# A change to a kernel

A Trainium2 kernel in Tile. Each change is traced through the code before it is run; then its result is given, and at the end why.

## The inputs

From the reference program:

~~~python
D_MODEL = 1024
BATCH = 1
SEQ = 2048
DEPTH = 1
BRANCH_WIDTH = D_MODEL // 2
N_BRANCH = 3
LN_EPS = 1e-5
RW_HEAD_DIM = 64
RW_HEADS = BRANCH_WIDTH // RW_HEAD_DIM
RW_DECAY_RANK = 64
RW_ICLR_RANK = 64
RW_GN_EPS = 64e-5
M2_HEAD_DIM = 64
M2_HEADS = BRANCH_WIDTH // M2_HEAD_DIM
M2_GROUPS = 2
M2_STATE = 128
M2_CONV = 4
M2_CHUNK = 128
M2_EPS = 1e-5
GLA_HEADS = 4
GLA_KEY_DIM = BRANCH_WIDTH // 2
GLA_VAL_DIM = BRANCH_WIDTH
GLA_GATE_RANK = 16
GLA_GATE_TAU = 16.0
GLA_CHUNK = 64
GLA_EPS = 1e-5
DEEPNORM_ALPHA = (2.0 * DEPTH) ** 0.25
DEEPNORM_BETA = (8.0 * DEPTH) ** -0.25
RW_SHIFT_WIDTH = 3 * BRANCH_WIDTH + RW_DECAY_RANK + RW_ICLR_RANK
M2_XBC_WIDTH = BRANCH_WIDTH + 2 * M2_GROUPS * M2_STATE
IN_SIZES = (RW_SHIFT_WIDTH, BRANCH_WIDTH,
            M2_XBC_WIDTH, M2_HEADS, BRANCH_WIDTH,
            GLA_KEY_DIM, GLA_KEY_DIM, GLA_VAL_DIM, GLA_GATE_RANK, BRANCH_WIDTH,
            N_BRANCH * D_MODEL)
IN_WIDTH = sum(IN_SIZES)
~~~

The reference program's inputs, by name, type and shape:

~~~text
x: float32 [1, 2048, 1024]
c: float32 [1, 1024]
ada_w: float32 [1, 1024, 3072]
ada_b: float32 [1, 3072]
w_in: float32 [1, 1024, 8344]
rw_mu: float32 [1, 1664]
rw_w0: float32 [1, 512]
rw_w_up: float32 [1, 64, 512]
rw_a0: float32 [1, 512]
rw_a_up: float32 [1, 64, 512]
rw_k_k: float32 [1, 512]
rw_k_a: float32 [1, 512]
rw_r_k: float32 [1, 8, 64]
rw_ln_g: float32 [1, 512]
rw_ln_b: float32 [1, 512]
m2_conv_w: float32 [1, 4, 1024]
m2_conv_b: float32 [1, 1024]
m2_dt_bias: float32 [1, 8]
m2_a_log: float32 [1, 8]
m2_d_skip: float32 [1, 8]
m2_norm_w: float32 [1, 512]
gla_gk_up: float32 [1, 16, 256]
gla_gk_b: float32 [1, 256]
gla_norm_w: float32 [1, 128]
w_branch: float32 [1, 3, 512, 1024]
w_out: float32 [1, 1024, 1024]
post_g: float32 [1, 1024]
post_b: float32 [1, 1024]
~~~

## The kernel

This version passes the check below. Parts that the changes do not touch are left out, as marked.

~~~python
from contextlib import contextmanager
import numpy as np
import concourse.bass as bass
from concourse import mybir
F32 = mybir.dt.float32
F32R = mybir.dt.float32r
U32 = mybir.dt.uint32
AF = mybir.ActivationFunctionType
ALU = mybir.AluOpType
PSUM = bass.MemoryType.PSUM
P = 128
SEQ = 2048
D = 1024
T = 512
NQ = SEQ // T
KD = D // P
ALPHA = 2.0 ** 0.25
CH = 64
NCH = T // CH
NU = 2
RW_C = float(np.exp(-0.5))
_V = {}
_n = 0
for _name, _cnt in (("mu", 13), ("w0", 4), ("a0", 4), ("k_k", 4), ("k_a", 4), ("r_k", 4),
                    ("ln_g", 4), ("ln_b", 4), ("cw", 32), ("cb", 8), ("dtb", 1), ("alog", 1),
                    ("dskip", 4), ("m2nw", 4), ("gkb", 2), ("glanw", 1), ("adab", 16), ("c", 8)):
    _V[_name] = _n
    _n += _cnt
NVEC = _n
_C = {}
_n = 0
for _name, _cnt in (("ident", P), ("gmask", P), ("causal", P), ("bones", P), ("one", 1),
                    ("eps5", 1), ("epsgn", 1), ("epskk", 1), ("expkk", 1), ("m24", 1),
                    ("scan64", T), ("scan128", T), ("ones", P)):
    _C[_name] = _n
    _n += _cnt
NCON = _n
def consts():
    a = np.zeros((P, NCON), np.float32)
    def put(name, v):
        v = np.asarray(v, np.float32)
        a[:, _C[name]:_C[name] + v.shape[1]] = v
    i = np.arange(P)
    put("ident", np.eye(P))
    src, dst = i[:, None] % 64, i[None, :] % 64
    put("gmask", np.where(i[None, :] < 64, src < dst, src <= dst))
    put("causal", i[:, None] <= i[None, :])
    put("bones", i[:, None] // 64 == i[None, :] // 64)
    put("one", np.ones((P, 1)))
    put("ones", np.ones((P, P)))
    t = np.arange(T)
    put("scan64", np.broadcast_to(t % CH != 0, (P, T)))
    put("scan128", np.broadcast_to(t % P != 0, (P, T)))
    put("eps5", np.full((P, 1), 1e-5))
    put("epsgn", np.full((P, 1), 64e-5))
    put("epskk", np.full((P, 1), 1e-24 * 65536.0))
    put("expkk", np.full((P, 1), 0.5 * np.log(65536.0)))
# ... lines 58 to 62 left out
SBUF_TAGS = {
    "wr": (K2, 4), "wh": (K2, 4), "wl": (K2, 4), "hTh": (K2, KD), "hTl": (K2, KD),
    "ar": (K4, 4), "bk": (K4, 4), "A": (K4, 8), "Tt": (K4, 2), "iN": (K4, 1), "iU": (K4, 1), "ld": (K4, 1),
    "v": (K2, 4), "k": (K2, 2), "y": (K2, 2), "G": (520, 1),
    "r": (K2, 1), "d": (K2, 1), "GI": (K2, 1), "ta": (K2, 1), "sq": (K2, 1), "kn": (K2, 1), "th": (K2, 1),
    "wm": (K2, 1), "sgo": (K2, 1), "p2": (K2, 1), "iX": (256, 1), "ysq": (K2, 1),
    "cA": (K2, 1), "cB": (K2, 1), "wn": (K2, 1), "SV": (K2, 2), "bt": (256, 2), "st": (K2, 2), "hs": (128, 6),
}
PSUM_TAGS = {"mm": 2, "pA": 1, "pB": 1, "pC": 1, "pD": 2, "pE": 1}
DECAY, MIX, INV, POST, LATE, NEXT, STATS = 100, -100, 200, 200, 300, 80, 40
def sb(g, tag, shape, dt=F32):
    n, bufs = SBUF_TAGS[tag]
    size = 1
    for x in shape[1:]:
        size *= x
    assert size <= n, (tag, shape)
    t = g.sp.tile([P, n], dt, name=tag, tag=tag, bufs=bufs)[0:shape[0], 0:size]
    if len(shape) == 3:
        t = t.rearrange("p (a b) -> p a b", a=shape[1])
    elif len(shape) == 4:
        t = t.rearrange("p (a b c) -> p a b c", a=shape[1], b=shape[2])
    return t
def small(g, tag, shape, bufs=2):
    return g.sp.tile(list(shape), F32, name=tag, tag=tag, bufs=bufs)
def pt(g, tag, shape=(P, T)):
    t = g.pp.tile([P, T], F32, name=tag, tag=tag, bufs=PSUM_TAGS[tag])
    size = 1
    for x in shape[1:]:
        size *= x
    t = t[0:shape[0], 0:size]
    if len(shape) == 3:
        t = t.rearrange("p (a b) -> p a b", a=shape[1])
    elif len(shape) == 4:
        t = t.rearrange("p (a b c) -> p a b c", a=shape[1], b=shape[2])
    return t
@contextmanager
def later(g, n):
    with g.tc.high_priority(-n):
        yield
TILES = {}
_cols = []
def _tile(key, parts):
    TILES[key] = len(_cols)
    _cols.append(parts)
# ... lines 107 to 125 left out
NTILE = len(_cols)
def build(tc, A, out, dbg=None, nq=NQ, phases=("m", "r", "o")):
    nc = tc.nc
    g = Ctx()
    g.tc, g.nc, g.A, g.nq = tc, nc, A, nq
    dbg = dbg or {}
    dram = tc.dram_tile
    g.y_dram = [dbg[f"y{b}"] if f"y{b}" in dbg else dram([512, SEQ], F32, name=f"yd{b}") for b in range(3)]
    g.h_dram = dbg["h"] if "h" in dbg else dram([D, SEQ], F32, name="hd")
    g.acs_dram = dram([NQ, 8, T], F32, name="acsd")
    g.gate_dram = dram([1, D], F32, name="gated")
    g.gates_dram = dram([NQ, 24, P, T], F32, name="gatesd")
    with tc.tile_pool(name="base", bufs=1) as base, tc.tile_pool(name="sp", bufs=1) as sp, \
            tc.tile_pool(name="pp", bufs=1, space=PSUM) as pp:
        g.base, g.sp, g.pp = base, sp, pp
        vec = base.tile([P, NVEC], F32, name="vec")
        nc.sync.dma_start(vec, A["vec"])
        cs = base.tile([P, _C["scan64"]], F32, name="cs")
        nc.sync.dma_start(cs, A["con"][:, :_C["scan64"]])
        g.scan = base.tile([P, T], F32, name="scan")
        g.vec = vec
        g.v = lambda name, i=0: vec[:, _V[name] + i:_V[name] + i + 1]
        g.c = lambda name, n=1: cs[:, _C[name]:_C[name] + n]
        g.ident = g.c("ident", P)
        g.cmask = base.tile([P, P], U32, name="cmask")
        nc.vector.tensor_scalar(g.cmask, g.c("causal", P), 0.5, None, ALU.is_gt)
        g.ones = base.tile([P, P], F32R, name="onesr")
        ones = sb(g, "th", [P, P])
        nc.sync.dma_start(ones, A["con"][:, _C["ones"]:_C["ones"] + P])
        nc.scalar.copy(g.ones, ones)
        g.shift = base.tile([P, KD], F32, name="shift")
        g.scale1 = base.tile([P, KD], F32, name="scale1")
        g.csil = base.tile([P, KD], F32, name="csil")
        srcs = []
        g.planned, g.gated = [0] * NQ, [0] * NQ
        if "m" in phases:
            srcs += m_weights(g, nq)
        if "r" in phases:
            srcs += r_weights(g, nq)
        if "o" in phases:
            srcs += o_weights(g, nq)
        g.W = Weights(g, srcs, 3)
        g.early = None
        g.early_o = "o" in phases
        if "m" in phases:
            g.x0 = norm_x(g, 0)
        ada(g)
        if "m" in phases:
            phase_m(g, nq)
        if "r" in phases:
            phase_r(g, nq)
        if "o" in phases:
            phase_o(g, out, nq)
def ada_tile(g, k, n, tag):
    w = sb(g, tag, [P, D])
    g.nc.sync.dma_start(w, g.A["ada_w"].rearrange("(k p) n -> k p n", p=P)[k][:, n * D:(n + 1) * D])
    return w
def ada_sum(g, k, w, acc):
    c = g.csil[:, k:k + 1]
    if k == 0:
        g.nc.vector.tensor_scalar(acc, w, c, None, ALU.mult)
    else:
        g.nc.vector.scalar_tensor_tensor(acc, w, c, acc, ALU.mult, ALU.add)
def ada(g):
    nc = g.nc
    cv = g.vec[:, _V["c"]:_V["c"] + KD]
    th = small(g, "adath", [P, KD], 1)
    nc.scalar.activation(th, cv, AF.Tanh, scale=0.5)
    nc.vector.scalar_tensor_tensor(g.csil, th, 1.0, cv, ALU.add, ALU.mult)
    nc.vector.tensor_scalar(g.csil, g.csil, 0.5, None, ALU.mult)
    ab = g.vec[:, _V["adab"]:_V["adab"] + 16]
    acc = sb(g, "ar", [P, D])
    rows = [pt(g, tag, [1, T]) for tag in ("pB", "pC")]
    for k in range(KD):
        w = ada_tile(g, k, 0, "A")
        for i in range(2):
            nc.tensor.matmul(rows[i], g.csil[:, k:k + 1], w[:, i * T:(i + 1) * T], start=k == 0, stop=k == KD - 1)
        ada_sum(g, k, ada_tile(g, k, 1, "bk"), acc)
    row = sb(g, "ar", [1, D])
    for i in range(2):
        nc.scalar.copy(row[:, i * T:(i + 1) * T], rows[i])
    col = pt(g, "pD", [P, 2, KD])
    for i in range(KD):
        nc.tensor.matmul(col[:, 0, i:i + 1], row[:, i * P:(i + 1) * P], g.c("one")[0:1], start=True, stop=True)
    nc.vector.tensor_tensor(g.shift, col[:, 0], ab[:, 0:8], ALU.add)
    for i in range(KD):
        nc.tensor.matmul(col[:, 1, i:i + 1], acc[:, i * P:(i + 1) * P], g.c("one"), start=True, stop=True)
    nc.vector.scalar_tensor_tensor(g.scale1, col[:, 1], 1.0, ab[:, 8:16], ALU.add, ALU.add)
def ada_gate(g):
    nc = g.nc
    acc = sb(g, "iU", [P, D])
    for k in range(KD):
        ada_sum(g, k, ada_tile(g, k, 2, "A"), acc)
    gb = sb(g, "ld", [1, D])
    nc.sync.dma_start(gb, g.A["adabg"][None, :])
    for n in range(2):
        ns = slice(n * 512, (n + 1) * 512)
        ps = pt(g, "pB", [1, 512])
        nc.tensor.matmul(ps, g.c("one"), acc[:, ns], start=True, stop=True)
        nc.vector.scalar_tensor_tensor(gb[:, ns], ps, 1.0, gb[:, ns], ALU.add, ALU.add)
    nc.sync.dma_start(g.gate_dram, gb)
class Weights:
    def __init__(self, g, srcs, ahead):
        self.g, self.ahead = g, ahead
        self.srcs = [s[:, i:i + 512] for s in srcs for i in range(0, s.shape[1], 512)]
        self.i = 0
        self.ready = []
    def _fetch(self):
        g, nc = self.g, self.g.nc
        src = self.srcs[self.i]
        self.i += 1
        n = src.shape[1]
        hi, lo = sb(g, "wh", [P, n], F32R), sb(g, "wl", [P, n], F32R)
        load_split(g, src, hi, lo, "wr")
        self.ready.append((hi, lo))
    def fetch(self):
        while self.i < len(self.srcs) and len(self.ready) <= self.ahead:
            self._fetch()
    def next(self):
        self.fetch()
        return self.ready.pop(0)
def wtile(g, key):
    return g.A["w_in"][TILES[key]]
def proj(g, ps, hT):
    nc = g.nc
    hh, hl = hT
    for k in range(KD):
        if k % 4 == 0:
            wh, wl = g.W.next()
        a, b = (w[:, k % 4 * P:(k % 4 + 1) * P] for w in (wh, wl))
        nc.tensor.matmul(ps, a, hh[k], start=k == 0, stop=False)
        nc.tensor.matmul(ps, a, hl[k], start=False, stop=False)
        nc.tensor.matmul(ps, b, hh[k], start=False, stop=k == KD - 1)
def split2(g, src, hi, lo):
    g.nc.scalar.copy(hi, src)
    g.nc.vector.tensor_tensor(lo, src, hi, ALU.subtract)
def colsum(g, ps, x, tags, start, stop):
    hi, lo = (sb(g, tag, [P, T], F32R) for tag in tags)
    split2(g, x, hi, lo)
    g.nc.tensor.matmul(ps, g.ones, hi, start=start, stop=False)
    g.nc.tensor.matmul(ps, g.ones, lo, start=False, stop=stop)
def load_split(g, src, hi, lo, stage):
    raw = sb(g, stage, [P, src.shape[1]])
    g.nc.sync.dma_start(raw, src)
    split2(g, raw, hi, lo)
def load_hT(g, q, stage=("wr",)):
    hh, hl = [], []
    for k in range(KD):
        a, b = sb(g, "hTh", [P, T], F32R), sb(g, "hTl", [P, T], F32R)
        load_split(g, g.h_dram[k * P:(k + 1) * P, q * T:(q + 1) * T], a, b,
                   stage[k % len(stage)])
        hh.append(a)
        hl.append(b)
    return hh, hl
def norm_x(g, q):
    nc = g.nc
    xn = []
    for tb in range(T // P):
        x = sb(g, "A", [P, D])
        nc.sync.dma_start(x, g.A["x"][q * T + tb * P:q * T + (tb + 1) * P, :])
        st = small(g, "lnst", [P, 2, 6])
        for i in range(2):
            nc.vector.bn_stats(st[:, i], x[:, i * 512:(i + 1) * 512])
        mv = small(g, "lnmv", [P, 2])
        nc.vector.bn_aggr(mv, st)
        rs = small(g, "lnrs", [P, 2])
        nc.scalar.activation(rs[:, 0:1], mv[:, 1:2], AF.Ln, bias=g.c("eps5"))
        nc.scalar.activation(rs[:, 1:2], rs[:, 0:1], AF.Exp, scale=-0.5)
        nc.vector.tensor_scalar(x, x, mv[:, 0:1], rs[:, 1:2], ALU.subtract, ALU.mult)
        xn.append(x)
    return xn
def norm_hT(g, q, xn):
    nc = g.nc
    hh, hl = [], []
    for k in range(KD):
        p = pt(g, ("pA", "pE")[k % 2])
        for tb in range(T // P):
            nc.tensor.transpose(p[:, tb * P:(tb + 1) * P], xn[tb][:, k * P:(k + 1) * P], g.ident)
        h = sb(g, "k", [P, T])
        nc.scalar.activation(h, p, AF.Identity, scale=g.scale1[:, k:k + 1], bias=g.shift[:, k:k + 1])
        nc.sync.dma_start(g.h_dram[k * P:(k + 1) * P, q * T:(q + 1) * T], h)
        a, b = sb(g, "hTh", [P, T], F32R), sb(g, "hTl", [P, T], F32R)
# ... lines 308 to 311 left out
def mproj(g, hT):
    ps = pt(g, "mm")
    proj(g, ps, hT)
    return ps
# ... lines 316 to 324 left out
        for hp in range(2):
# ... lines 326 to 331 left out
def phase_m(g, nq):
    nc, base = g.nc, g.base
    m = Ctx()
    m.cw = base.tile([P, 40], F32, name="cwh")
    nc.vector.tensor_scalar(m.cw, g.vec[:, _V["cw"]:_V["cw"] + 40], 0.5, None, ALU.mult)
    m.nw = base.tile([P, 5], F32, name="nwh")
# ... lines 338 to 341 left out
    m.ahead = base.tile([8, 1], F32, name="ahead")
    nc.scalar.activation(m.ahead, g.v("alog")[0:8], AF.Exp)
    nc.vector.tensor_scalar(m.ahead, m.ahead, -1.0, None, ALU.mult)
    m.halo = base.tile([P, 8, 3], F32, name="halo")
    nc.vector.memset(m.halo, 0.0)
# ... lines 347 to 349 left out
        a = sb(g, "A", [P, 4, P])
        nc.gpsimd.memset(a, 0.0)
        m.att.append(a)
    m.state = [None, None]
    m.stbuf = [sb(g, "st", [P, 2, 4, 64]) for _ in range(2)]
    m.gstate = [None, None]
    for q in range(nq):
        m.hT = norm_hT(g, q, norm_x(g, q) if q else g.x0)
        ps = mproj(g, m.hT)
        m.gkd = sb(g, "wm", [48, T])
        nc.scalar.copy(m.gkd[32:48], ps[32:48])
        dt = sb(g, "d", [8, T])
        nc.scalar.activation(dt, ps[0:8], AF.Identity, bias=g.v("dtb")[0:8])
        with later(g, DECAY):
            m_decays(g, m, q, dt)
        xs0 = sb(g, "bk", [P, 2, T])
        bc0 = sb(g, "ar", [P, 2, T])
        m.vt = []
        for i, (n, o) in enumerate(((0, xs0[:, 0]), (1, xs0[:, 1]), (4, bc0[:, 0]), (6, bc0[:, 1]))):
# ... lines 369 to 373 left out
        xs1 = sb(g, "bk", [P, 2, T])
        bc1 = sb(g, "ar", [P, 2, T])
        for n, o in ((2, xs1[:, 0]), (3, xs1[:, 1]), (5, bc1[:, 0]), (7, bc1[:, 1])):
            conv(g, m, n, o)
        mamba_group(g, m, q, 1, xs1, bc1)
        gates_ahead(g, m, q, ("m", "g"))
        for hp in range(2):
            gla(g, m, q, hp)
def m_decays(g, m, q, dt):
    nc = g.nc
    e, u, ln = (sb(g, tag, [8, T]) for tag in ("GI", "ta", "kn"))
    nc.scalar.activation(e, dt, AF.Abs)
    nc.scalar.activation(e, e, AF.Exp, scale=-1.0)
    nc.vector.tensor_scalar(u, e, 1.0, None, ALU.add)
    nc.scalar.activation(ln, u, AF.Ln)
    nc.vector.scalar_tensor_tensor(u, u, -1.0, e, ALU.add, ALU.subtract)
    nc.scalar.activation(e, ln, AF.Exp, scale=-1.0)
    nc.vector.tensor_tensor(u, u, e, ALU.mult)
    nc.vector.tensor_tensor(ln, ln, u, ALU.subtract)
    nc.vector.scalar_tensor_tensor(dt, dt, 0.0, ln, ALU.max, ALU.add)
    nc.vector.tensor_scalar(u, dt, m.ahead, None, ALU.mult)
    acs = sb(g, "ysq", [8, T])
    nc.vector.tensor_tensor_scan(acs, g.scan[0:8], u, 0.0, ALU.mult, ALU.add)
    nc.sync.dma_start(g.acs_dram[q], acs)
    p = pt(g, "pD", [P, 4, 2, 8])
    for b in range(4):
        nc.tensor.transpose(p[:, b, 0], dt[:, b * P:(b + 1) * P], g.ident[0:8, 0:8])
        nc.tensor.transpose(p[:, b, 1], acs[:, b * P:(b + 1) * P], g.ident[0:8, 0:8])
    m.tok = small(g, "tok", [P, 4, 2, 8])
    nc.vector.tensor_copy(m.tok, p)
def conv(g, m, i, o):
    nc = g.nc
    ps = mproj(g, m.hT)
    R = sb(g, "G", [P, T + 3])
    nc.scalar.copy(R[:, 3:], ps)
    nc.scalar.activation(o, ps, AF.Identity, scale=m.cw[:, 24 + i:25 + i], bias=m.cw[:, 32 + i:33 + i])
    nc.vector.tensor_copy(R[:, 0:3], m.halo[:, i])
    nc.vector.tensor_copy(m.halo[:, i], R[:, T:T + 3])
    for j in range(3):
        nc.vector.scalar_tensor_tensor(o, R[:, j:j + T], m.cw[:, j * 8 + i:j * 8 + i + 1], o,
                                       ALU.mult, ALU.add)
    th = sb(g, "th", [P, T])
    nc.scalar.activation(th, o, AF.Tanh)
    nc.vector.scalar_tensor_tensor(o, th, 1.0, o, ALU.add, ALU.mult)
def silu2(g, m, o):
    ps = mproj(g, m.hT)
    th = sb(g, "th", [P, T])
    g.nc.scalar.activation(th, ps, AF.Tanh, scale=0.5)
    g.nc.vector.scalar_tensor_tensor(o, th, 1.0, ps, ALU.add, ALU.mult)
def mamba_group(g, m, q, gr, xs, bc):
    nc = g.nc
# ... lines 425 to 427 left out
    for i in range(2):
        for j in range(2):
            nc.sync.dma_start(ea[64 * j:64 * j + 64, i],
                              g.acs_dram[q, h0 + 2 * i + j].partition_broadcast(64))
    nc.scalar.activation(ea, ea, AF.Exp)
    tdt = m.tok[:, :, 0, h0:h0 + 4]
    tac = m.tok[:, :, 1, h0:h0 + 4]
    zg = sb(g, "ar", [P, 2, T])
# ... lines 436 to 453 left out
        sv = sb(g, "SV", [P, 2, 4, 64])
# ... lines 455 to 467 left out
        st = m.state[gr]
# ... lines 469 to 491 left out
    pm = pt(g, "pD")
# ... lines 493 to 496 left out
        sq = sb(g, "sq", [P, T])
# ... lines 498 to 500 left out
    nc.scalar.activation(iv, pm, AF.Ln, scale=0.25 / 256, bias=g.c("eps5"))
    nc.scalar.activation(iv, iv, AF.Exp, scale=-0.5)
# ... lines 503 to 506 left out
def gla_values(g, m):
    nc = g.nc
    pv = mproj(g, m.hT)
    vc = sb(g, "ld", [P, T])
    nc.scalar.copy(vc, pv)
    p = pt(g, "pB", [P, 4, P])
    for b in range(4):
        nc.tensor.transpose(p[:, b], vc[:, b * P:(b + 1) * P], g.ident)
    vt = sb(g, "v", [P, 4, P])
    nc.scalar.copy(vt, p)
    return vt
def gla(g, m, q, hp):
# ... lines 519 to 525 left out
    nc.scalar.activation(f(d1), pg, AF.Abs, bias=gb)
    nc.scalar.activation(d1, d1, AF.Exp, scale=-1.0)
    nc.scalar.activation(d1, d1, AF.Ln, bias=1.0)
# ... lines 529 to 533 left out
    nc.scalar.activation(E1, d1, AF.Exp, scale=tau)
    nc.scalar.activation(d1, d1, AF.Exp, scale=-tau)
    nc.scalar.activation(d2, d2, AF.Exp, scale=-tau)
    nc.scalar.activation(cs, cs, AF.Exp, scale=tau)
# ... lines 538 to 543 left out
    pq = mproj(g, m.hT)
# ... lines 545 to 560 left out
        js = slice(64 * j, 64 * j + 64)
# ... lines 562 to 565 left out
    S = []
# ... lines 567 to 580 left out
    for j in range(2):
        h = hp * 2 + j
        js = slice(64 * j, 64 * j + 64)
# ... lines 584 to 589 left out
        sq = sb(g, "sq", [P, T])
# ... lines 591 to 593 left out
        pm = pt(g, "pC")
        colsum(g, pm, sq, ("cB", "p2"), True, True)
        iv = sq
        nc.scalar.activation(iv, pm, AF.Ln, scale=1.0 / P, bias=g.c("eps5"))
        nc.scalar.activation(iv, iv, AF.Exp, scale=-0.5)
        nc.vector.tensor_tensor(o, o, iv, ALU.mult)
        nc.sync.dma_start(g.y_dram[2][h * P:(h + 1) * P, q * T:(q + 1) * T], o)
BORDER = (1, 2, 0)
HALF = 4
GATES = [(b, i) for i0 in range(0, KD, HALF) for b in BORDER for i in range(i0, i0 + HALF)]
AHEAD = {("r", "r0"): 1, ("r", "r1"): 1, ("r", "v0"): 1, ("r", "v1"): 1, ("r", "g0"): 1, ("r", "g1"): 1,
         ("r", "end"): 7, ("m", "e0"): 2}
def gate_keys(g, q, point):
    n = AHEAD.get(point, 0)
    at = g.planned[q]
    g.planned[q] += n
    return [("lg", b * 8 + i) for b, i in GATES[at:at + n]]
def gates_ahead(g, m, q, point):
    nc = g.nc
    for _ in range(AHEAD.get(point, 0)):
        ps = mproj(g, m.hT)
        t = sb(g, "th", [P, T])
        nc.scalar.activation(t, ps, AF.Tanh, scale=0.5)
        nc.sync.dma_start(g.gates_dram[q, g.gated[q]], t)
        g.gated[q] += 1
def r_weights(g, nq):
    keys = []
    for q in range(nq):
        keys.append("wdad")
        for u in range(4 // NU):
            hps = range(u * NU, (u + 1) * NU)
            last = u == 4 // NU - 1 and q == nq - 1
            for i, hp in enumerate(hps):
                for point, key in (("k", ("k", hp)), ("r", ("r", hp))):
                    keys += gate_keys(g, q, ("r", point + str(i))) + [key]
            for i, hp in enumerate(hps):
                for point, key in (("v", ("v", hp)), ("g", ("rg", hp))):
                    keys += gate_keys(g, q, ("r", point + str(i))) + [key]
# ... lines 632 to 634 left out
def phase_r(g, nq):
# ... lines 636 to 639 left out
    m.up = sb(g, "cA", [P, 512], F32R), sb(g, "cB", [P, 512], F32R)
    load_split(g, g.A["rw_up"], *m.up, "sq")
    def vop(name, n, out, mul, add):
        t = base.tile([P, n], F32, name=out)
        nc.vector.tensor_scalar(t, v[:, _V[name]:_V[name] + n], mul, add, ALU.mult, ALU.add)
        return t
# ... lines 646 to 649 left out
    m.kab = vop("k_a", 4, "kab", -0.5, 1.0)
    m.lng = vop("ln_g", 4, "lngh", 0.5, 0.0)
    m.lnb = vop("ln_b", 4, "lnbh", 0.5, 0.0)
    m.rkh = vop("r_k", 4, "rkh", 0.5, 0.0)
    m.prev = base.tile([P, 13], F32, name="prev")
    nc.vector.memset(m.prev, 0.0)
    nu = 4 // NU
    m.state = [None] * nu
    m.stbuf = [sb(g, "st", [P, 2, NU, CH]) for _ in range(nu)]
    nlane = NU * 2 * NCH * 2
    m.nd = g.tc.dram_tile([nq * nu, 2 * NU, 64, NCH, P], F32, name="nd")
    m.ud, m.td = (g.tc.dram_tile([nq * nu, nlane, 1024], F32, name=n) for n in ("ud", "td"))
    m.sd = g.tc.dram_tile([nq * 4, 2, P, T], F32, name="sd")
    for q in range(nq):
        m.hT = load_hT(g, q, KEYS if q else ("wr",))
        wm = rw_mix(g, m, 12, "sq")
        nc.scalar.activation(wm[0:64], wm[0:64], AF.Tanh)
        m.wm = sb(g, "wm", [P, T], F32R), sb(g, "wn", [P, T], F32R)
        split2(g, wm, *m.wm)
        for u in range(nu):
            hps = [rw_keys(g, m, q, u * NU + i, str(i)) for i in range(NU)]
            with later(g, INV):
                rw_inverse(g, m, q * nu + u, hps)
            for i, h in enumerate(hps):
                rw_values(g, m, q, u * NU + i, h, str(i))
            if q == nq - 1 and u == nu - 1:
                gates_ahead(g, m, q, ("r", "end"))
            if g.early_o and q == nq - 1 and u == nu - 1:
                ys = o_load(g, 0, BORDER[:2], EARLY)
                g.early = load_hT(g, 0, KEYS[4:]), ys
            rw_merge(g, m, hps)
            rw_chain(g, m, q, u, hps)
def rw_mix(g, m, i, tag):
    nc = g.nc
    ps = mproj(g, m.hT)
    o = sb(g, tag, [P, T])
    mu = g.v("mu", i)
    with later(g, MIX):
        nc.scalar.activation(o, ps, AF.Copy, scale=m.mu1[:, i:i + 1])
        nc.vector.scalar_tensor_tensor(o[:, 1:T], ps[:, 0:T - 1], mu, o[:, 1:T], ALU.mult, ALU.add)
        nc.vector.scalar_tensor_tensor(o[:, 0:1], m.prev[:, i:i + 1], mu, o[:, 0:1], ALU.mult, ALU.add)
        nc.vector.tensor_copy(m.prev[:, i:i + 1], ps[:, T - 1:T])
    return o
def rw_keys(g, m, q, hp, at):
    nc = g.nc
    h = Ctx()
    cb = lambda t: t.rearrange("p (c t) -> p c t", c=NCH)
    col = lambda t: t[:, hp:hp + 1]
    pw, pa = pt(g, "pA"), pt(g, "pB")
    for n, (a, b) in enumerate(((0, 0), (0, 1), (1, 0))):
        for o, js in ((pw, slice(0, 64)), (pa, slice(64, 128))):
            nc.tensor.matmul(o, m.up[a][js, hp * P:(hp + 1) * P], m.wm[b][js], start=n == 0, stop=n == 2)
    cs = sb(g, "d", [P, T])
    nc.scalar.activation(cs, pw, AF.Tanh, scale=0.5, bias=col(m.w0h))
    nc.vector.tensor_scalar(cs, cs, 1.0, None, ALU.add)
    nc.vector.tensor_tensor_scan(cs, g.scan, cs, 0.0, ALU.mult, ALU.add)
    G = sb(g, "G", [P, NCH, CH + 1])
    nc.gpsimd.memset(G[:, :, 0:1], 1.0)
    nc.scalar.activation(G[:, :, 1:], cb(cs), AF.Exp, scale=-0.5 * RW_C)
    GI = sb(g, "GI", [P, T])
    nc.scalar.activation(GI, cs, AF.Exp, scale=0.5 * RW_C)
    h.gc = small(g, "gc", [P, NCH], 4)
    nc.vector.tensor_copy(h.gc, G[:, :, CH])
    ta = sb(g, "ta", [P, T])
    nc.scalar.activation(ta, pa, AF.Tanh, scale=0.5, bias=col(m.a0h))
    gates_ahead(g, m, q, ("r", "k" + at))
    k = rw_mix(g, m, 4 + hp, "k")
    sq = sb(g, "sq", [P, T])
    nc.scalar.activation(sq, k, AF.Square, scale=g.v("k_k", hp))
    pn = pt(g, "pA")
    nc.tensor.matmul(pn, g.c("bones", P), sq, start=True, stop=True)
    nc.scalar.activation(sq, pn, AF.Relu, bias=g.c("m24"))
    nc.scalar.activation(sq, sq, AF.Ln, scale=65536.0, bias=g.c("epskk"))
    nc.scalar.activation(sq, sq, AF.Exp, scale=-0.5, bias=g.c("expkk"))
    kn = sb(g, "kn", [P, T])
    nc.vector.scalar_tensor_tensor(kn, k, g.v("k_k", hp), sq, ALU.mult, ALU.mult)
    gates_ahead(g, m, q, ("r", "r" + at))
    r = rw_mix(g, m, hp, "r")
    h.ar = sb(g, "ar", [P, NCH, 2, CH])
    h.bk = sb(g, "bk", [P, NCH, 2, CH])
    nc.vector.tensor_tensor(h.ar[:, :, 1], cb(r), G[:, :, 1:], ALU.mult)
    nc.vector.tensor_tensor(h.ar[:, :, 0], cb(kn), G[:, :, 0:CH], ALU.mult)
    nc.vector.scalar_tensor_tensor(kn, ta, 1.0, kn, ALU.add, ALU.mult)
    nc.vector.scalar_tensor_tensor(h.bk[:, :, 0], cb(kn), -0.5, cb(GI), ALU.mult, ALU.mult)
    nc.vector.tensor_scalar(ta, ta, col(m.kah), col(m.kab), ALU.mult, ALU.add)
    nc.vector.tensor_tensor(k, k, ta, ALU.mult)
    nc.vector.tensor_tensor(h.bk[:, :, 1], cb(k), cb(GI), ALU.mult)
    nc.vector.scalar_tensor_tensor(k, r, col(m.rkh), k, ALU.mult, ALU.mult)
    h.rk = k
    h.A = []
    for j in range(2):
        js = slice(64 * j, 64 * j + 64)
        A = sb(g, "A", [P, NCH, P])
        for c4 in range(0, NCH, 4):
            p = pt(g, "pB", [P, 4, P])
            for i in range(4):
                c = c4 + i
                nc.tensor.matmul(p[:, i], h.bk[js, c].rearrange("p x t -> p (x t)"),
                                 h.ar[js, c].rearrange("p x t -> p (x t)"), start=True, stop=True)
            nc.vector.tensor_tensor(A[:, c4:c4 + 4], p, g.c("gmask", P)[:, None, :].to_broadcast([P, 4, P]),
                                    ALU.mult)
        h.A.append(A)
    return h
def rw_values(g, m, q, hp, h, at):
# ... lines 754 to 756 left out
    pb = pt(g, "pA")
    nc.tensor.matmul(pb, g.c("bones", P), h.rk, start=True, stop=True)
    p2 = sb(g, "p2", [P, T])
    nc.vector.tensor_tensor(p2, pb, h.v, ALU.mult)
    gates_ahead(g, m, q, ("r", "g" + at))
    pg = mproj(g, m.hT)
    th = sb(g, "th", [P, T])
    nc.scalar.activation(th, pg, AF.Tanh, scale=0.5)
    sg = sb(g, "sgo", [P, T])
    nc.vector.scalar_tensor_tensor(sg, th, 1.0, pg, ALU.add, ALU.mult)
    nc.vector.scalar_tensor_tensor(p2, p2, m.lnb[:, hp:hp + 1], sg, ALU.add, ALU.mult)
    nc.sync.dma_start(m.sd[q * 4 + hp, 0], sg)
    nc.sync.dma_start(m.sd[q * 4 + hp, 1], p2)
def rw_inverse(g, m, ui, hps):
    nc = g.nc
    NH = 2 * NU
    nl = NH * NCH * 2
    view = lambda d: d[ui].rearrange("(b h c) (r t) -> r h c b t", h=NH, c=NCH, b=2, r=32)
    ud, td = view(m.ud), view(m.td)
    N = sb(g, "iN", [nl, 32, 32])
    for i, h in enumerate(hps):
        for j in range(2):
            hd = 2 * i + j
            nc.sync.dma_start(m.nd[ui, hd], h.A[j][0:64])
            for b in range(2):
                ln = (b * NH + hd) * NCH
                rows = slice(32 * b, 32 * b + 32)
                nc.sync.dma_start(N[ln:ln + NCH], m.nd[ui, hd, rows, :, rows].rearrange("r c t -> c r t"))
    U = sb(g, "iU", [nl, 32, 32])
    nc.gpsimd.memset(U, 0.0)
    nc.gpsimd.memset(U.rearrange("l r t -> l (r t)")[:, 0:1024:33], 1.0)
    for t in range(31):
        a, b = t + 1, 31 - t
        x = sb(g, "iX", [nl, a, b])
        nc.vector.tensor_tensor(x, U[:, 0:a, t:t + 1].to_broadcast([nl, a, b]),
                                N[:, t:t + 1, t + 1:].to_broadcast([nl, a, b]), ALU.mult)
        nc.vector.tensor_tensor(U[:, 0:a, t + 1:], U[:, 0:a, t + 1:], x, ALU.add)
    nc.sync.dma_start(m.ud[ui].rearrange("l (r t) -> l r t", r=32), U)
    V = sb(g, "iN", [nl, 32, 32])
    nc.vector.tensor_copy(V, U.rearrange("l r t -> l t r"))
    nc.sync.dma_start(m.td[ui].rearrange("l (r t) -> l r t", r=32), V)
    m.td11 = td[:, :, :, 0]
    m.Tt = sb(g, "Tt", [P, NU, NCH, CH])
    for j in range(2):
        nc.gpsimd.memset(m.Tt[64 * j + 32:64 * j + 64, :, :, 0:32], 0.0)
        for b in range(2):
            for i in range(NU):
                nc.sync.dma_start(m.Tt[64 * j + 32 * b:64 * j + 32 * b + 32, i, :, 32 * b:32 * b + 32],
                                  ud[:, 2 * i + j, :, b])
def rw_merge(g, m, hps):
    nc = g.nc
    Tt = m.Tt
    for i, h in enumerate(hps):
        T11 = sb(g, "ysq", [32, 2 * NCH, 32])
        nc.sync.dma_start(T11.rearrange("p (h c) t -> p h c t", h=2), m.td11[:, 2 * i:2 * i + 2])
        px = pt(g, "pE", [P, NCH, 32])
        for j in range(2):
            for c in range(NCH):
                nc.tensor.matmul(px[64 * j + 32:64 * j + 64, c], h.A[j][0:32, c, 32:64],
                                 T11[:, j * NCH + c], start=True, stop=True)
        X = sb(g, "iX", [P, NCH, 32])
        for j in range(2):
            rs = slice(64 * j + 32, 64 * j + 64)
            nc.scalar.copy(X[rs], px[rs])
        p = pt(g, "pE", [P, NCH, 32])
        for j in range(2):
            rs = slice(64 * j + 32, 64 * j + 64)
            for c in range(NCH):
                nc.tensor.matmul(p[64 * j:64 * j + 32, c], X[rs, c], Tt[rs, i, c, 32:64],
                                 start=True, stop=True)
        for j in range(2):
            rs = slice(64 * j, 64 * j + 32)
            nc.scalar.copy(Tt[rs, i, :, 32:64], p[rs])
def rw_chain(g, m, q, u, hps):
    nc = g.nc
    Tt = m.Tt
    S = m.state[u]
    gc = small(g, "gcu", [P, NU, NCH])
    for i, h in enumerate(hps):
        nc.gpsimd.tensor_copy(gc[:, i], h.gc)
    y = [sb(g, "y", [P, T]) for _ in hps]
    SV = None
    for c in range(NCH):
        if c % 2 == 0:
            pv = pt(g, "pD", [P, NU, P])
            for i, h in enumerate(hps):
                nc.tensor.transpose(pv[:, i], h.v[:, c * CH:(c + 2) * CH], g.ident)
            SV = sb(g, "SV", [P, 2, NU, P])
            nc.scalar.copy(SV[64:128, 0], pv[0:64])
            nc.scalar.copy(SV[64:128, 1], pv[64:128])
        sv = SV[:, c % 2]
        ahead = pt(g, "pD", [P, 4, P])
        pb = ahead[:, 0:2]
        for i, h in enumerate(hps):
            nc.tensor.transpose(pb[:, i], h.bk[:, c].rearrange("p x t -> p (x t)"), g.ident)
        bt = sb(g, "bt", [P, NU, P])
        nc.scalar.copy(bt, pb)
        pv = ahead[:, 2].rearrange("p (i t) -> p i t", i=NU)
        for i, h in enumerate(hps):
            for j in range(2):
                nc.tensor.matmul(pv[64 * j:64 * j + 64, i], h.A[j][64:128, c, 0:64],
                                 sv[64:128, i, 64 * j:64 * j + 64], start=True, stop=True)
        P1 = sb(g, "hs", [P, NU, CH])
        nc.scalar.copy(P1, pv)
        now = pt(g, "pC", [P, 4, P])
        if S is not None:
            pc = now[:, 0].rearrange("p (i t) -> p i t", i=NU)
            for i, h in enumerate(hps):
                for j in range(2):
                    js = slice(64 * j, 64 * j + 64)
                    nc.tensor.matmul(pc[js, i], h.ar[js, c, 0], S[js, i], start=True, stop=True)
            nc.vector.tensor_tensor(P1, pc, P1, ALU.add)
        for j in range(2):
            js = slice(64 * j, 64 * j + 64)
            pc = (now[0:64, 1], ahead[0:64, 3])[j].rearrange("p (i t) -> p i t", i=NU)
            for i in range(NU):
                nc.tensor.matmul(pc[:, i], Tt[js, i, c], P1[js, i], start=True, stop=True)
            (nc.vector.tensor_copy if j else nc.scalar.copy)(sv[0:64, :, js], pc)
        ps = now[:, 2].rearrange("p (i t) -> p i t", i=NU)
        for i, h in enumerate(hps):
            for j in range(2):
                js = slice(64 * j, 64 * j + 64)
                nc.tensor.matmul(ps[js, i], bt[:, i, js], sv[:, i, js], start=True, stop=True)
        if c % 4 == 0:
            py = pt(g, "pE", [P, NU, 4, CH])
        for i, h in enumerate(hps):
            for j in range(2):
                js = slice(64 * j, 64 * j + 64)
                o = py[js, i, c % 4]
                nc.tensor.matmul(o, sv[:, i, js], h.A[j][:, c, 64:128], start=True, stop=S is None)
                if S is not None:
                    nc.tensor.matmul(o, S[js, i], h.ar[js, c, 1], start=False, stop=True)
        if c % 4 == 3:
            for i in range(NU):
                nc.scalar.copy(y[i][:, (c - 3) * CH:(c + 1) * CH],
                               py[:, i].rearrange("p c t -> p (c t)"))
        Sn = m.stbuf[u][:, c % 2]
        gb = gc[:, :, c:c + 1].to_broadcast([P, NU, CH])
        if S is None:
            nc.vector.tensor_tensor(Sn, ps, gb, ALU.mult)
        else:
            nc.vector.tensor_tensor(Sn, ps, S, ALU.add)
            nc.vector.tensor_tensor(Sn, Sn, gb, ALU.mult)
        S = Sn
    m.state[u] = S
    with later(g, POST):
        for i in range(NU):
            rw_norm(g, m, q, u * NU + i, y[i])
def rw_norm(g, m, q, hp, y):
    nc = g.nc
    ld = sb(g, "ld", [P, 2, T])
    nc.sync.dma_start(ld, m.sd[q * 4 + hp].rearrange("x p t -> p x t"))
    pm = pt(g, "pE")
    nc.tensor.matmul(pm, g.c("bones", P), y, start=True, stop=True)
    nc.vector.scalar_tensor_tensor(y, pm, -1.0 / 64, y, ALU.mult, ALU.add)
    sq = sb(g, "ysq", [P, T])
    nc.scalar.activation(sq, y, AF.Square)
    pq = pt(g, "pE")
    nc.tensor.matmul(pq, g.c("bones", P), sq, start=True, stop=True)
    nc.scalar.activation(sq, pq, AF.Ln, scale=1.0 / 64, bias=g.c("epsgn"))
    nc.scalar.activation(sq, sq, AF.Exp, scale=-0.5)
    nc.vector.tensor_tensor(y, y, sq, ALU.mult)
    nc.vector.scalar_tensor_tensor(y, y, m.lng[:, hp:hp + 1], ld[:, 0], ALU.mult, ALU.mult)
    nc.vector.tensor_tensor(y, y, ld[:, 1], ALU.add)
    nc.sync.dma_start(g.y_dram[0][hp * P:(hp + 1) * P, q * T:(q + 1) * T], y)
KEYS = ("d", "GI", "ta", "kn", "r", "sq", "G", "th")
EARLY, STAGE = KEYS[:4], ("SV", "st")
def o_weights(g, nq):
    srcs = []
    for q in range(nq):
        for n, (b, i) in enumerate(GATES):
            if n >= g.planned[q]:
                srcs.append(wtile(g, ("lg", b * 8 + i)))
            srcs.append(g.A["w_branch"][b * 8 + i])
        for n in range(2):
            if n == 0 or q < nq - 1:
                srcs += [g.A["w_out"][n, k] for k in range(KD // 2)]
    return srcs
def o_load(g, q, branches, stage):
    tags = {1: ("A",) * 4, 2: ("bk", "bk", "ar", "ar"), 0: ("A",) * 4}
    ys = {}
    for b in branches:
        ys[b] = []
        for k in range(4):
            t = sb(g, tags[b][k], [P, 2, T], F32R)
            load_split(g, g.y_dram[b][k * P:(k + 1) * P, q * T:(q + 1) * T], t[:, 0], t[:, 1],
                       stage[k % len(stage)])
            ys[b].append(t)
    return ys
def phase_o(g, out, nq):
    nc = g.nc
    gate1 = sb(g, "ld", [P, D])
    nc.sync.dma_start(gate1, g.gate_dram[0].partition_broadcast(P))
    post = []
    for n in range(2):
        row = []
        for name, tag in (("post_g", ("sgo", "p2")[n]), ("post_b", ("cB", "G")[n])):
            t = sb(g, tag, [P, 512])
            nc.sync.dma_start(t, g.A[name][n * 512:(n + 1) * 512].partition_broadcast(P))
            row.append(t)
        post.append(row)
    mtags = ("iN", "iU", "ar", "ar", "Tt", "Tt", "bk", "bk")
    xtags = ("y", "y", "d", "GI", "ta", "kn", "r", "wm")
    branch = 0
    for q in range(nq):
        if q == 0:
            hT, ys = g.early or (load_hT(g, 0), o_load(g, 0, BORDER[:2], EARLY))
            ys.update(o_load(g, 0, BORDER[2:], STAGE))
        else:
            ys, hT = nxt
        mg = []
        acc = {}
        for n, (b, i) in enumerate(GATES):
# ... lines 970 to 978 left out
            for k in range(4):
                a, l = wh[:, k * P:(k + 1) * P], wl[:, k * P:(k + 1) * P]
                yh, yl = ys[b][k][:, 0], ys[b][k][:, 1]
                nc.tensor.matmul(pb, a, yh, start=k == 0, stop=False)
                nc.tensor.matmul(pb, a, yl, start=False, stop=False)
                nc.tensor.matmul(pb, l, yh, start=False, stop=k == 3)
            if i not in acc:
                acc[i] = sb(g, ("v", "v", "sq", "cA")[i % HALF], [P, T])
                nc.vector.scalar_tensor_tensor(acc[i], sg, 1.0, pb, ALU.add, ALU.mult)
            else:
# ... lines 989 to 995 left out
        if q + 1 < nq:
            with later(g, NEXT):
                nxt = o_load(g, q + 1, BORDER[:2], STAGE)
                nxt = nxt, load_hT(g, q + 1, STAGE)
# ... lines 1000 to 1008 left out
        if q == nq - 1:
            hh, hl = [], []
            for k in range(KD):
                a, b = sb(g, "hTh", [P, T], F32R), sb(g, "hTl", [P, T], F32R)
                load_split(g, g.A["w_out"][1, k // 2][:, (k % 2) * 512:(k % 2 + 1) * 512], a, b,
                           STAGE[k % 2])
                hh.append(a)
                hl.append(b)
        st = small(g, "ost", [P, 4, 2, 6], 1)
        for n in range(2):
            po = [pt(g, tag) for tag in (("mm", "mm", "pA", "pB"), ("pE", "pC", "pD", "pD"))[n]]
            last = n == 1 and q == nq - 1
            def column(tb, k, w1, w2):
                mh, ml = (mg[k][:, i, tb * P:(tb + 1) * P] for i in range(2))
                nc.tensor.matmul(po[tb], mh, w1, start=k == 0, stop=False)
                nc.tensor.matmul(po[tb], mh, w2, start=False, stop=False)
                nc.tensor.matmul(po[tb], ml, w1, start=False, stop=k == KD - 1)
            if not last:
                for k in range(KD):
                    w = g.W.next()
                    for tb in range(4):
                        column(tb, k, *w)
            for tb in range(4):
                if last:
                    for k in range(KD):
                        column(tb, k, hh[k], hl[k])
                t = sb(g, ("th", "ysq")[tb % 2], [P, T])
                nc.vector.tensor_tensor(t, po[tb], gate1[:, n * 512:(n + 1) * 512], ALU.mult)
                nc.vector.scalar_tensor_tensor(xr[tb][n], xr[tb][n], ALPHA, t, ALU.mult, ALU.add)
                with later(g, STATS if n == 0 or not last else 0):
                    nc.vector.bn_stats(st[:, tb, n], xr[tb][n])
                if last:
                    last_norm(g, q, (tb,), xr, st, post, out)
        if q < nq - 1:
            with later(g, LATE):
                last_norm(g, q, range(4), xr, st, post, out)
def last_norm(g, q, tbs, xr, st, post, out):
    nc = g.nc
    n = len(tbs)
    mv, rs = small(g, "omv", [P, 4, 2])[:, 0:n], small(g, "ors", [P, 4])[:, 0:n]
    for i, tb in enumerate(tbs):
        nc.vector.bn_aggr(mv[:, i], st[:, tb])
    nc.scalar.activation(rs, mv[:, :, 1], AF.Ln, bias=g.c("eps5"))
    nc.scalar.activation(rs, rs, AF.Exp, scale=-0.5)
    for i, tb in enumerate(tbs):
        for j in range(2):
# ... lines 1055 to 1058 left out
def layout(**i):
    f = np.float32
    ch = lambda a: np.ascontiguousarray(np.asarray(a).reshape(-1, P).T)
    vec = np.zeros((P, NVEC), f)
    def put(name, v):
        vec[:v.shape[0], _V[name]:_V[name] + v.shape[1]] = v
# ... lines 1065 to 1075 left out
    w = np.asarray(i["w_in"])[0]
    kt = lambda a: a.reshape(-1, P, a.shape[1]).transpose(1, 0, 2)
    wt = np.zeros((NTILE, P, KD, P), f)
    for t, parts in enumerate(_cols):
        for c0, n, at in parts:
# ... lines 1081 to 1083 left out
    wo = np.asarray(i["w_out"])[0]
    wot = np.ascontiguousarray(wo.reshape(KD // 2, 2, P, 2, 512).transpose(3, 0, 2, 1, 4))
    return {
        "x": np.ascontiguousarray(i["x"][0]),
        "vec": vec, "con": consts(),
        "w_in": wt.reshape(NTILE, P, KD * P),
        "w_branch": wbt.reshape(24, P, 512),
        "w_out": wot.reshape(2, KD // 2, P, 1024),
        "ada_w": np.ascontiguousarray(i["ada_w"][0]),
        "adabg": np.ascontiguousarray(i["ada_b"][0][2048:]),
# ... lines 1094 to 1098 left out
def kernel(**inputs):
    import concourse.bacc as bacc
    import concourse.tile as tile
    from concourse.bass_utils import run_bass_kernel_spmd
    nc = bacc.Bacc("TRN2", target_bir_lowering=False, num_devices=1)
    arrays = layout(**{k: np.asarray(v) for k, v in inputs.items()})
    A = {k: nc.dram_tensor("in_" + k, v.shape, mybir.dt.from_np(v.dtype), kind="ExternalInput").ap()
         for k, v in arrays.items()}
    out = nc.dram_tensor("out_0_dram", (SEQ, D), F32, kind="ExternalOutput").ap()
    with tile.TileContext(nc) as tc:
        build(tc, A, out)
    r = run_bass_kernel_spmd(nc, [{"in_" + k: v for k, v in arrays.items()}], core_ids=[0])
    return r.results[0]["out_0_dram"].reshape(1, SEQ, D)
~~~

## The check

Each version is built for the chip and then run in the instruction-level simulator with its race detector on. The run must end, and the outputs must be finite and agree with the reference within bounds. A version can fail by a data race, a semaphore race, a deadlock, NaN or inf, wrong values, a read of memory that it has not written, or a refusal by the build. The simulator fills memory that was never written with NaN and refuses most reads of bytes that still belong to an earlier tile. Tile gives a tile its slot at its first write; tiles of one tag take their slots in the order in which the code first writes them, while other ready work may be reordered; a deadlock over slots is found when the kernel is built.

## Change 1, to the kernel above

~~~diff
--- before.py
+++ after.py
@@ -7,6 +7,7 @@
 U32 = mybir.dt.uint32
 AF = mybir.ActivationFunctionType
 ALU = mybir.AluOpType
+AX = mybir.AxisListType
 PSUM = bass.MemoryType.PSUM
 P = 128
 SEQ = 2048
@@ -189,7 +190,7 @@
 def ada(g):
     nc = g.nc
     cv = g.vec[:, _V["c"]:_V["c"] + KD]
-    th = small(g, "adath", [P, KD], 1)
+    th = sb(g, "GI", [P, KD])
     nc.scalar.activation(th, cv, AF.Tanh, scale=0.5)
     nc.vector.scalar_tensor_tensor(g.csil, th, 1.0, cv, ALU.add, ALU.mult)
     nc.vector.tensor_scalar(g.csil, g.csil, 0.5, None, ALU.mult)
@@ -834,7 +835,6 @@
     gc = small(g, "gcu", [P, NU, NCH])
     for i, h in enumerate(hps):
         nc.gpsimd.tensor_copy(gc[:, i], h.gc)
-    y = [sb(g, "y", [P, T]) for _ in hps]
     SV = None
     for c in range(NCH):
         if c % 2 == 0:
@@ -878,18 +878,23 @@
                 js = slice(64 * j, 64 * j + 64)
                 nc.tensor.matmul(ps[js, i], bt[:, i, js], sv[:, i, js], start=True, stop=True)
         if c % 4 == 0:
-            py = pt(g, "pE", [P, NU, 4, CH])
+            y, py = sb(g, "y", [P, 2, NU, P]), pt(g, "pE", [P, 2, NU, CH])
+        rows = slice(64 * (c % 2), 64 * (c % 2) + 64)
+        yc = y[:, c % 4 // 2].rearrange("p i (j x) -> p i j x", j=2)
+        p0 = ahead[64:128, 3].rearrange("p (i t) -> p i t", i=NU)
         for i, h in enumerate(hps):
             for j in range(2):
                 js = slice(64 * j, 64 * j + 64)
-                o = py[js, i, c % 4]
-                nc.tensor.matmul(o, sv[:, i, js], h.A[j][:, c, 64:128], start=True, stop=S is None)
+                o = (p0, py[rows, c % 4 // 2])[j][:, i]
+                nc.tensor.matmul(o, h.A[j][:, c, 64:128], sv[:, i, js], start=True, stop=S is None)
                 if S is not None:
-                    nc.tensor.matmul(o, S[js, i], h.ar[js, c, 1], start=False, stop=True)
+                    nc.tensor.matmul(o, h.ar[js, c, 1], S[js, i], start=False, stop=True)
+        nc.scalar.copy(yc[rows, :, 0], p0)
         if c % 4 == 3:
-            for i in range(NU):
-                nc.scalar.copy(y[i][:, (c - 3) * CH:(c + 1) * CH],
-                               py[:, i].rearrange("p c t -> p (c t)"))
+            nc.scalar.copy(y.rearrange("p c i (j x) -> p (c i) j x", j=2)[:, :, 1],
+                           py.rearrange("p c i x -> p (c i) x"))
+            with later(g, POST):
+                rw_norm(g, m, q, u, c // 4, y)
         Sn = m.stbuf[u][:, c % 2]
         gb = gc[:, :, c:c + 1].to_broadcast([P, NU, CH])
         if S is None:
@@ -899,26 +904,36 @@
             nc.vector.tensor_tensor(Sn, Sn, gb, ALU.mult)
         S = Sn
     m.state[u] = S
-    with later(g, POST):
-        for i in range(NU):
-            rw_norm(g, m, q, u * NU + i, y[i])
-def rw_norm(g, m, q, hp, y):
-    nc = g.nc
-    ld = sb(g, "ld", [P, 2, T])
-    nc.sync.dma_start(ld, m.sd[q * 4 + hp].rearrange("x p t -> p x t"))
-    pm = pt(g, "pE")
-    nc.tensor.matmul(pm, g.c("bones", P), y, start=True, stop=True)
-    nc.vector.scalar_tensor_tensor(y, pm, -1.0 / 64, y, ALU.mult, ALU.add)
-    sq = sb(g, "ysq", [P, T])
-    nc.scalar.activation(sq, y, AF.Square)
-    pq = pt(g, "pE")
-    nc.tensor.matmul(pq, g.c("bones", P), sq, start=True, stop=True)
-    nc.scalar.activation(sq, pq, AF.Ln, scale=1.0 / 64, bias=g.c("epsgn"))
-    nc.scalar.activation(sq, sq, AF.Exp, scale=-0.5)
-    nc.vector.tensor_tensor(y, y, sq, ALU.mult)
-    nc.vector.scalar_tensor_tensor(y, y, m.lng[:, hp:hp + 1], ld[:, 0], ALU.mult, ALU.mult)
-    nc.vector.tensor_tensor(y, y, ld[:, 1], ALU.add)
-    nc.sync.dma_start(g.y_dram[0][hp * P:(hp + 1) * P, q * T:(q + 1) * T], y)
+def rw_norm(g, m, q, u, half, y):
+    nc = g.nc
+    t = slice(half * 4 * CH, (half + 1) * 4 * CH)
+    ld = sb(g, "ld", [P, 2, NU, 4 * CH])
+    for i in range(NU):
+        nc.sync.dma_start(ld[:, :, i], m.sd[q * 4 + u * NU + i, :, :, t].rearrange("x p t -> p x t"))
+    ng = 4 * NU
+    y8 = y.rearrange("p c i (j x) -> p (c i j) x", j=2)
+    st = small(g, "gst", [P, 2, ng], 1)
+    wide = lambda a: a[:, :, None].to_broadcast([P, ng, CH])
+    nc.vector.reduce_sum(st[:, 0], y8, axis=AX.X)
+    nc.vector.scalar_tensor_tensor(y8, wide(st[:, 0]), -1.0 / 64, y8, ALU.mult, ALU.add)
+    sq = sb(g, "ysq", [P, ng, CH])
+    nc.scalar.activation(sq, y8, AF.Square)
+    nc.vector.reduce_sum(st[:, 1], sq, axis=AX.X)
+    nc.scalar.activation(st[:, 1], st[:, 1], AF.Ln, scale=1.0 / 64, bias=g.c("epsgn"))
+    nc.scalar.activation(st[:, 1], st[:, 1], AF.Exp, scale=-0.5)
+    nc.vector.tensor_tensor(y8, y8, wide(st[:, 1]), ALU.mult)
+    p = pt(g, "pE", [P, NU, 2, P])
+    for i in range(NU):
+        for c in range(2):
+            nc.tensor.transpose(p[:, i, c], y[:, c, i], g.ident)
+    p = p.rearrange("p i c t -> p i (c t)")
+    o = sb(g, "ysq", [P, NU, 4 * CH])
+    for i in range(NU):
+        hp = u * NU + i
+        nc.vector.scalar_tensor_tensor(o[:, i], p[:, i], m.lng[:, hp:hp + 1], ld[:, 0, i], ALU.mult, ALU.mult)
+    nc.vector.tensor_tensor(o, o, ld[:, 1], ALU.add)
+    nc.sync.dma_start(g.y_dram[0][u * NU * P:(u + 1) * NU * P, q * T + t.start:q * T + t.stop]
+                      .rearrange("(i p) t -> p i t", p=P), o)
 KEYS = ("d", "GI", "ta", "kn", "r", "sq", "G", "th")
 EARLY, STAGE = KEYS[:4], ("SV", "st")
 def o_weights(g, nq):
~~~

### Trace

1. Hunks in order.
- `AX` is added.
- `ada`: `th` moves from tag "adath" to tag "GI" (1 buffer), shape [128, 8].
- `rw_chain`: the per-call list `y` is removed.
- `rw_chain` loop: one `y` [128, 2, 2, 128] (tag "y", 2 buffers) and one `py` [128, 2, 2, 64] ("pE", 1 buffer) per four chunks. The output matmuls swap operands. Head j=0 goes to `p0` = `ahead[64:128, 3]` ("pD"), j=1 to `py`. A ScalarE copy is added per chunk, and `rw_norm` is called at c = 3 and 7.
- The trailing `rw_norm` calls go.
- New `rw_norm`: tags "ld", "gst", "ysq" twice, "pE" once; reductions, transposes, one DMA to `y_dram[0]`.

2. `th` on "GI". `Tanh` writes it and one `scalar_tensor_tensor` reads it. Printed code before `ada` uses "A", "th" and small tags, and `Weights` fetches nothing yet. The next printed "GI" tile is `e` in `m_decays`, written after `th` in code, and it needs only `g.csil` done. No cycle forms.

3. Sizes. K2 is defined in omitted lines, but `sb(g, "y", [P, T])` passed, so K2 ≥ 512. New `y` is 2·2·128 = 512. `ld` is 2·2·256 = 1024, as before. `sq` is 8·64 = 512 and `o` is 2·256 = 512. PSUM `p` is 512, one bank. "gst" is 64 bytes per partition and "adath" at 32 bytes leaves, so growth is negligible.

4. Output matmuls. Old: lhsT `sv[:, i, js]` [128, 64], rhs `h.A[j][:, c, 64:128]` [128, 64], giving [value, time]. Swapped, the result is [time, value]. The second matmul has lhsT `h.ar[js, c, 1]` [64 key, 64 time] and rhs `S[js, i]` [64 key, 64 value], both starting at partition 64j. It yields [time, value] too. Outputs start at PSUM partition 64 (`p0`) or 0/64 (`py[rows]`), which are legal column positions.

5. Are the written-bits disturbed? The Trainium skill (PSUM — Partial Sum Buffer) states that `first_mm` clears bits, not data, over the bank and the quadrants written, and that matmuls start and complete in program order. The issue order per chunk is: p0[:,0] start and accumulate, py i=0 start and accumulate, then the same for i=1. Each pair is adjacent, so no start falls inside an open group. Other contents of `ahead` (`pb`, `pv`, `pc`) are all `start=True, stop=True` and only read afterwards. `p0` takes partitions 64..127 of columns 384..511, and `ahead[0:64, 3]` takes 0..63, so the bytes are disjoint. With `S is None` (q=0, c=0) the single matmul stops itself.

6. Row tiles in one bank. The same page warns that two TensorE writes from different row tiles of one tiling mode into one bank and quadrant collide, and Tile gives two TensorE instructions queue order only. Writes per bank:
- `p0` (quadrants 2, 3): a full 128-row matmul, then rows 0..63.
- `py`: a full 128-row matmul, then rows 64..127 only.
So the two half-height tiles land in different banks. The other half-tile writer of `ahead` quadrants 2, 3 is `pv[64:128, i]` from `h.A[j][64:128, c, 0:64]`, rows 64..127, against the new rows-0..63 accumulate. The chain between them is `pv` → `nc.scalar.copy(P1, pv)` → `pc` matmuls → copy into `sv[0:64, :, js]` → the `p0` start matmul, which reads `sv[:, i, 0:64]`. That semaphore chain puts `pv` complete first. `ahead[0:64, 3]` (rows 64..127) is in quadrants 0, 1. It is also issued before `ps` with j=1, which waits on the VectorE copy of that result.

7. `py` across chunks. c=0: rows 0:64, column block 0. c=1: rows 64:128, block 0. c=2: rows 0:64, block 1. c=3: rows 64:128, block 1. All 128×256 elements are written before the copy at c=3. The half-height writes all use rows 64..127. c=4 takes a new tile and c=7 completes it the same way.

8. Filling `y`. `nc.scalar.copy(yc[rows, :, 0], p0)` reads partitions 64..127 and writes 0..63 on even c. Each operand takes its partitions from its own dim 0, both start on quadrant boundaries with 64 partitions, and both shapes are [64, 2, 64]. Over c=0..3 this fills j=0 for both row halves and both blocks. The c=3 copy fills j=1: view [128, 4, 64] with stride 128 from `py` [128, 4, 64], whose (c i) merge has strides 128 and 64 and is contiguous. Every byte of `y` is written before `reduce_sum`. Same-bank reads by ScalarE against TensorE or VectorE on `ahead` are serialized by Tile within the tensor.

9. Layout. `y[p, c2, i, 64j + x]` holds time half·256 + c2·128 + p, since p = 64·(c%2) + t. The 8 groups of `y8` are heads, and x is the 64 values. Mean: `wide(sum)·(-1/64) + y8`. Variance: sum of squares with `scale=1.0 / 64`, `epsgn`. This equals the old block-ones matmul. The argument of `Ln` is positive. Both SBUF inputs start at partition 0, and everything is fp32.

10. Transposes. `y[:, c, i]` [128 time, 128 channel] goes to `p[:, i, c]`, so `p[:, i]` is [channel, 256 time] in order. `m.sd[..., :, :, t]` as "p x t" gives `ld[:, 0, i]` = `sg` and `ld[:, 1, i]` = `p2` over the same times; `rw_values` writes both before `rw_chain`. One PSUM input only. For u=1, q=3, half=1: `sd` index 14, 15, rows 256..511, columns 1792..2047, inside [512, 2048]. Row u·256 + i·128 + p equals hp·128 + p.

11. Slot deadlock on "pE" (1 buffer)? The write order is `px`, `p`, `px`, `p` (merge), `py`(0), norm `p`(0), `py`(1), norm `p`(1). `py`(0) frees at the c=3 copy. Norm `p`(0) needs `y`(0), `st`, `sq`. "ysq" order is `T11` twice, `sq`, `o`, `sq`, `o`; `T11` frees in `rw_merge`. `sq` frees at the second `reduce_sum`, before `o` is written. `o` reads `p` and `ld`, then frees `p`. `py`(1) at c=4 therefore waits on the norm, which depends on nothing from c ≥ 4. Meanwhile `ahead`(4) stays held until its `p0` copy, which needs no "pE" slot, and it is one of two "pD" slots, the other holding the spent `pv`. The chain stalls but resumes.

12. Remaining tags. "ld" order is `ld`(0), `ld`(1), each freed by its own norm, later `gate1`. "y" has two slots for two halves. The early `o_load` and `load_hT` use KEYS tags, "A", "hTh" and "hTl", none needed by the norm. The removed block held no wait that others relied on; `y_dram[0]` is read by `o_load` in `phase_o`, later in code. Part of `rw_values` and `phase_o` is left out.

13. Weighing. No fault was found in values, coverage, slots or operands. The riskiest new access is the rows-0..63 accumulate into `p0`, in the bank that `pv` writes from rows 64..127. The copy into `sv[0:64, :, js]`, which the `p0` matmul reads, closes it. The forecast is a pass.

Verdict before the run: it passes the check (chance of passing: 77 in 100).

### Result

The version passed the check.

## Why change 1 passed

A near version failed with a data race:

~~~text
PsumBankConflict: PSUM bank conflict (core 0): PE WRITE(pE_9080) and the earlier PE WRITE(pE_9080) both use PSUM bank 5, partitions 64-95, and nothing orders them: the earlier instruction is PE instruction #4256 and engine PE is only synchronized with PE instructions through #4251. PSUM collision: two Tensor Engine matmuls from different row tiles (stationary operands at SBUF partitions 0 and 64, tiling mode 64x64) write the same PSUM bank quadrant (partitions 64-127 and 64-127) without ordering. The PE array runs different row tiles of one tiling mode concurrently; on trn2 this is NRT error 1004 (PSUM_COLLISION) at 4 or more fp32 columns per matmul and silently wrong sums at 1-2 columns.
[cut]
~~~

From that version to this one:

~~~diff
--- before.py
+++ after.py
@@ -879,16 +879,19 @@
                 nc.tensor.matmul(ps[js, i], bt[:, i, js], sv[:, i, js], start=True, stop=True)
         if c % 4 == 0:
-            py = pt(g, "pE", [P, 2, NU, P])
+            y, py = sb(g, "y", [P, 2, NU, P]), pt(g, "pE", [P, 2, NU, CH])
         rows = slice(64 * (c % 2), 64 * (c % 2) + 64)
+        yc = y[:, c % 4 // 2].rearrange("p i (j x) -> p i j x", j=2)
+        p0 = ahead[64:128, 3].rearrange("p (i t) -> p i t", i=NU)
         for i, h in enumerate(hps):
             for j in range(2):
                 js = slice(64 * j, 64 * j + 64)
-                o = py[rows, c % 4 // 2, i, js]
+                o = (p0, py[rows, c % 4 // 2])[j][:, i]
                 nc.tensor.matmul(o, h.A[j][:, c, 64:128], sv[:, i, js], start=True, stop=S is None)
                 if S is not None:
                     nc.tensor.matmul(o, h.ar[js, c, 1], S[js, i], start=False, stop=True)
+        nc.scalar.copy(yc[rows, :, 0], p0)
         if c % 4 == 3:
-            y = sb(g, "y", [P, 2, NU, P])
-            nc.scalar.copy(y, py)
+            nc.scalar.copy(y.rearrange("p c i (j x) -> p (c i) j x", j=2)[:, :, 1],
+                           py.rearrange("p c i x -> p (c i) x"))
             with later(g, POST):
                 rw_norm(g, m, q, u, c // 4, y)
~~~

The weakest place is the accumulate `nc.tensor.matmul(o, h.ar[js, c, 1], S[js, i], start=False, stop=True)`. Its stationary operand has 64 rows and starts at SBUF partition 0 for j=0 and at 64 for j=1, which are two row tiles. The deciding rule comes from the Trainium skill, "PSUM — Partial Sum Buffer": different row tiles may not write one bank and quadrant at once. The message agrees, and shows that queue order alone is not accepted.

In the near version `o = py[rows, c % 4 // 2, i, js]` put both j on the same partitions of the one "pE" tile. The message matches: two PE writes to `pE_9080`, "stationary operands at SBUF partitions 0 and 64", partitions 64-127. That fits an odd c, likely c=1, the first chunk of q=0 where `S` exists. The message names no lines, so the pair is likely the j=0 and j=1 accumulates.

The same matmul line stands in the passing version. There `o = (p0, py[rows, c % 4 // 2])[j][:, i]` protects it: j=0 goes to `ahead` ("pD"), and of the half-height tiles `py` receives only the one at partition 64. In `ahead`, the earlier partition-64 writer of partitions 64-127, `pv`, is ordered first through `P1`, `pc` and the copy into `sv[0:64, :, js]`. Behaviour on the chip: not run.

The trace in hindsight. Step 6 decided it: it separated the half-height tiles by bank, the very conflict of the near version, and closed `pv` against `p0` through the copy into `sv[0:64, :, js]`. At least two details are wrong, without effect on the forecast. Step 12 left "bk" and "ar" out of the tags that the early `o_load` writes for branch 2; the norm needs neither. Step 9 called the 8 groups of `y8` heads; they are four heads times two blocks of 128 times. Step 3 took K2 ≥ 512 from the passing tile, the definition being left out, and formed no SBUF total; the build's acceptance settles space. Step 2 rested on partly left-out `phase_m`, and steps 10 and 12 on partly left-out `rw_values` and `phase_o`. The result settles the slot order on "pE" and "ysq" of step 11, at the build, and, in the simulator only, the copy from partitions 64..127 to 0..63 of step 8.

To carry over. When a change swaps matmul operands or moves outputs, list for each PSUM tile the start partition of every half-height stationary operand and the quadrants written. Two different row tiles of one tiling mode on one bank and quadrant need to be kept apart, for example by separate PSUM tiles, or by a dependency through another engine or an explicit drain between them.
